# A change to a kernel

A Trainium2 kernel in Tile. Each change is traced through the code before it is run; then its result is given, and at the end why.

## The reference

~~~python
import jax, jax.numpy as jnp
from jax import lax
import numpy as np
D_MODEL = 1024
BATCH = 1
SEQ = 1024
DEPTH = 1
MIX_WIDTH = D_MODEL
ATTN_WIDTH = MIX_WIDTH // 2
ATTN_HEADS = 8
ATTN_HEAD_DIM = ATTN_WIDTH // ATTN_HEADS
DILATED_PATTERNS = ((128, 1), (512, 4), (2048, 16))
ATTN_BLOCK = 128
ATTN_PAD_UNIT = ATTN_BLOCK * 16
HGRN_WIDTH = MIX_WIDTH - ATTN_WIDTH
HGRN_EXPAND = 128
HGRN_HEADS = HGRN_WIDTH // HGRN_EXPAND
HGRN_FDIM = HGRN_EXPAND
HGRN_IDIM = HGRN_WIDTH // HGRN_HEADS
HGRN_CHUNK = 64
D_FF = 2816
CONV_WIDTH = 3
NORM_EPS = 1e-6
IN_SIZES = (ATTN_WIDTH, ATTN_WIDTH, ATTN_WIDTH, HGRN_WIDTH, HGRN_WIDTH, HGRN_WIDTH, HGRN_WIDTH)
IN_TOTAL = sum(IN_SIZES)
IN_SPLITS = [sum(IN_SIZES[:j + 1]) for j in range(len(IN_SIZES) - 1)]
kernel_name = 'hybrid_dilated_attn_hgrn2_convglu'
def rms_norm(x, g):
    xf = x.astype(jnp.float32)
    y = xf * lax.rsqrt(jnp.mean(xf * xf, axis=-1, keepdims=True) + NORM_EPS)
    return (y * g.astype(jnp.float32)).astype(x.dtype)
def dilated_branch(q, k, v, window, dilation):
    B, Sp, H, E = q.shape
    n_keys = window // dilation
    nb = Sp // (dilation * ATTN_BLOCK)
    shape = (B, nb, ATTN_BLOCK, dilation, H, E)
    qb, kb, vb = q.reshape(shape), k.reshape(shape), v.reshape(shape)
    def with_prev(t):
        prev = jnp.pad(t, ((0, 0), (1, 0), (0, 0), (0, 0), (0, 0), (0, 0)))[:, :-1]
        return jnp.concatenate([prev, t], axis=2)
    kw, vw = with_prev(kb), with_prev(vb)
    s = jnp.einsum('bnqrhe,bnkrhe->bnrhqk', qb, kw,
                   preferred_element_type=jnp.float32) * (E ** -0.5)
    qi = jnp.arange(ATTN_BLOCK)[:, None]
    kj = jnp.arange(2 * ATTN_BLOCK)[None, :]
    dist = qi + ATTN_BLOCK - kj
    blk = jnp.arange(nb)[:, None, None]
    valid = (dist >= 0) & (dist <= n_keys) & (blk * ATTN_BLOCK + kj - ATTN_BLOCK >= 0)
    s = jnp.where(valid[None, :, None, None], s, -jnp.inf)
    m = jnp.max(s, axis=-1)
    p = jnp.exp(s - m[..., None])
    l = jnp.sum(p, axis=-1)
    o = jnp.einsum('bnrhqk,bnkrhe->bnqrhe', p.astype(v.dtype), vw,
                   preferred_element_type=jnp.float32).reshape(B, Sp, H, E)
    m = m.transpose(0, 1, 4, 2, 3).reshape(B, Sp, H)
    l = l.transpose(0, 1, 4, 2, 3).reshape(B, Sp, H)
    return o, m, l
def dilated_attention(q, k, v):
    B, S, H, E = q.shape
    Sp = -(-S // ATTN_PAD_UNIT) * ATTN_PAD_UNIT
    pad = ((0, 0), (0, Sp - S), (0, 0), (0, 0))
    q, k, v = jnp.pad(q, pad), jnp.pad(k, pad), jnp.pad(v, pad)
    outs, maxes, sums = [], [], []
    for window, dilation in DILATED_PATTERNS:
        o, m, l = dilated_branch(q, k, v, window, dilation)
        outs.append(o)
        maxes.append(m)
        sums.append(l)
    ms, ls, os_ = jnp.stack(maxes), jnp.stack(sums), jnp.stack(outs)
    w = jnp.exp(ms - jnp.max(ms, axis=0, keepdims=True))
    den = jnp.sum(w * ls, axis=0)
    num = jnp.sum(w[..., None] * os_, axis=0)
    return (num / den[..., None])[:, :S]
def hgrn2_mixer(q, f, i, lb):
    B, S, H, K = q.shape
    V = i.shape[-1]
    C = HGRN_CHUNK
    nc = S // C
    qf = jax.nn.silu(q.astype(jnp.float32))
    forget = lb + (1.0 - lb) * jax.nn.sigmoid(f.astype(jnp.float32))
    key = 1.0 - forget
    log_f = jnp.log(forget)
    iv = i.astype(jnp.float32)
    qf = qf.reshape(B, nc, C, H, K)
    key = key.reshape(B, nc, C, H, K)
    log_f = log_f.reshape(B, nc, C, H, K)
    iv = iv.reshape(B, nc, C, H, V)
    b = jnp.cumsum(log_f, axis=2)
    q_dec = qf * jnp.exp(b)
    k_inv = key * jnp.exp(-b)
    A = jnp.einsum('bnthk,bnshk->bnhts', q_dec, k_inv)
    causal = jnp.tril(jnp.ones((C, C), dtype=bool))
    A = jnp.where(causal, A, 0.0)
    o_intra = jnp.einsum('bnhts,bnshv->bnthv', A, iv)
    b_end = b[:, :, -1]
    k_end = key * jnp.exp(b_end[:, :, None] - b)
    U = jnp.einsum('bnshk,bnshv->bnhkv', k_end, iv)
    decay = jnp.exp(b_end)
    def step(state, xs):
        d, u = xs
        return d[..., None] * state + u, state
    init = jnp.zeros((B, H, K, V), jnp.float32)
    _, states = lax.scan(step, init, (decay.transpose(1, 0, 2, 3), U.transpose(1, 0, 2, 3, 4)))
    states = states.transpose(1, 0, 2, 3, 4)
    o_inter = jnp.einsum('bnthk,bnhkv->bnthv', q_dec, states)
    return (o_intra + o_inter).reshape(B, S, H, V)
def conv_glu(u, w_up, conv_w, conv_b, w_down):
    S = u.shape[1]
    gate, val = jnp.split(u @ w_up, 2, axis=-1)
    gp = jnp.pad(gate, ((0, 0), (CONV_WIDTH - 1, 0), (0, 0)))
    conv = conv_b
    for j in range(CONV_WIDTH):
        conv = conv + conv_w[j] * gp[:, j:j + S]
    return (jax.nn.gelu(conv, approximate=False) * val) @ w_down
def setup_inputs(seed: int = 0) -> dict:
    key = jax.random.key(seed)
    ks = jax.random.split(key, 13)
    f32 = jnp.float32
    nrm = lambda k, shape: jax.random.normal(k, shape, f32)
    return {
        'x': nrm(ks[0], (BATCH, SEQ, D_MODEL)),
        'norm1_g': 1.0 + 0.02 * nrm(ks[1], (DEPTH, D_MODEL)),
        'w_in': nrm(ks[2], (DEPTH, D_MODEL, IN_TOTAL)) * D_MODEL ** -0.5,
        'attn_norm_g': 1.0 + 0.02 * nrm(ks[3], (DEPTH, ATTN_WIDTH)),
        'hgrn_norm_g': 1.0 + 0.02 * nrm(ks[4], (DEPTH, HGRN_WIDTH)),
        'hgrn_lb_logits': 0.1 * nrm(ks[5], (DEPTH + 1, HGRN_WIDTH)),
        'w_out': nrm(ks[6], (DEPTH, MIX_WIDTH, D_MODEL)) * MIX_WIDTH ** -0.5,
        'norm2_g': 1.0 + 0.02 * nrm(ks[7], (DEPTH, D_MODEL)),
        'w_up': nrm(ks[8], (DEPTH, D_MODEL, 2 * D_FF)) * D_MODEL ** -0.5,
        'conv_w': nrm(ks[9], (DEPTH, CONV_WIDTH, D_FF)) * CONV_WIDTH ** -0.5,
        'conv_b': 0.02 * nrm(ks[10], (DEPTH, D_FF)),
        'w_down': nrm(ks[11], (DEPTH, D_FF, D_MODEL)) * D_FF ** -0.5,
        'final_norm_g': 1.0 + 0.02 * nrm(ks[12], (D_MODEL,)),
    }
def reference(x, norm1_g, w_in, attn_norm_g, hgrn_norm_g, hgrn_lb_logits, w_out,
              norm2_g, w_up, conv_w, conv_b, w_down, final_norm_g):
    B, S, _ = x.shape
    lower_bounds = jnp.cumsum(jax.nn.softmax(hgrn_lb_logits.astype(jnp.float32), axis=0), axis=0)
    h = x
    for layer in range(DEPTH):
        u = rms_norm(h, norm1_g[layer])
        proj = u @ w_in[layer]
        aq, ak, av, hq, hf, hi, hg = jnp.split(proj, IN_SPLITS, axis=-1)
        attn = dilated_attention(aq.reshape(B, S, ATTN_HEADS, ATTN_HEAD_DIM),
                                 ak.reshape(B, S, ATTN_HEADS, ATTN_HEAD_DIM),
                                 av.reshape(B, S, ATTN_HEADS, ATTN_HEAD_DIM))
        attn = rms_norm(attn.reshape(B, S, ATTN_WIDTH), attn_norm_g[layer])
        lb = lower_bounds[layer].reshape(HGRN_HEADS, HGRN_FDIM)
        rec = hgrn2_mixer(hq.reshape(B, S, HGRN_HEADS, HGRN_FDIM),
                          hf.reshape(B, S, HGRN_HEADS, HGRN_FDIM),
                          hi.reshape(B, S, HGRN_HEADS, HGRN_IDIM), lb)
        rec = rms_norm(rec, hgrn_norm_g[layer].reshape(HGRN_HEADS, HGRN_IDIM))
        rec = rec * jax.nn.silu(hg.astype(jnp.float32).reshape(B, S, HGRN_HEADS, HGRN_IDIM))
        mixed = jnp.concatenate([attn.astype(jnp.float32), rec.reshape(B, S, HGRN_WIDTH)], axis=-1)
        h = h + mixed.astype(h.dtype) @ w_out[layer]
        u = rms_norm(h, norm2_g[layer])
        h = h + conv_glu(u, w_up[layer], conv_w[layer], conv_b[layer], w_down[layer]).astype(h.dtype)
    return rms_norm(h, final_norm_g)
_drawn_inputs = setup_inputs
def setup_inputs(seed=0):
    import zlib
    import numpy as np
    out = dict(_drawn_inputs(seed))
    spreads = {}
    factors = {'attn_norm_g': 4.947,
     'hgrn_norm_g': 8.0,
     'hgrn_lb_logits': 8.0,
     'norm2_g': 4.371,
     'conv_b': 6.374,
     'final_norm_g': 2.895}
    for name, (base, spread) in spreads.items():
        noise = np.random.default_rng([zlib.crc32(name.encode()), seed]).standard_normal(out[name].shape)
        drawn = base * np.exp(spread * noise) if base else spread * noise
        out[name] = __import__('jax').numpy.asarray(drawn.astype(out[name].dtype))
    for name, factor in factors.items():
        out[name] = (out[name] * factor).astype(out[name].dtype)
    return out
~~~

## The kernel

This version passes the check below. Parts that the changes do not touch are left out, as marked.

~~~python
import math
from contextlib import ExitStack
from itertools import islice
import concourse.bass as bass
import concourse.tile as tile
from concourse import mybir
from concourse._compat import with_exitstack
from concourse.masks import make_identity
F32 = mybir.dt.float32
F32R = mybir.dt.float32r
I32 = mybir.dt.int32
AF = mybir.ActivationFunctionType
ALU = mybir.AluOpType
PSUM = bass.MemoryType.PSUM
P = 128
SEQ = 1024
DM = 1024
NCT = DM // P
H2 = 512
NH = 8
DH = 64
NG = 4
NFF = 22
EPS = 1e-6
KS = 4
NPAIR = 10
BIG = 1e30
V_G1 = 0
V_AG = 8
V_HG = 12
V_LB = 16
V_G2 = 24
V_CW = 32
V_CB = V_CW + 3 * NFF
V_GF = V_CB + NFF
V_N = V_GF + 8
def f32(ap):
    return ap.bitcast(F32)
class Ring:
    def __init__(self, nc, pool, plan, tag="w", raws=5, depth=5, low=None):
        self.nc, self.pool, self.tag = nc, pool, tag
        self.RAWS, self.DEPTH, self.low = raws, depth, low or nc.gpsimd
        self.plan, self.at, self.live, self.n = list(plan), 0, {}, 0
        self.raws = 0
        self.aside = {}
        self.on_vector = ()
        self.order = self.pin = lambda ins: ins
        self.high = nc.scalar.copy
    def raw(self, src=None):
        t = self.pool.tile([P, H2], F32, tag=f"raw{self.tag}", name=f"raw{self.tag}{self.raws}", bufs=self.RAWS)
        self.raws += 1
        if src is not None:
            t = t[:, : src.shape[-1]]
            self.order(self.nc.sync.dma_start(t, src))
        return t
    def fill(self, count=99):
        while count and self.at < len(self.plan):
# ... lines 58 to 68 left out
            else:
                self.n += 1
                hi = self.pool.tile([P, H2], F32R, tag=f"{self.tag}hi", name=f"{self.tag}hi{i}", bufs=self.DEPTH)
                lo = self.pool.tile([P, H2], F32R, tag=f"{self.tag}lo", name=f"{self.tag}lo{i}", bufs=self.DEPTH)
# ... lines 73 to 76 left out
    def get(self, key):
        return self.live[key]
    def done(self, key):
        del self.live[key]
        self.n -= key not in self.aside
        self.fill()
class Mix:
    def __init__(self, nc, w):
        self.nc, self.w, self.g1 = nc, w, None
    def part(self, i):
        return self.w[:, H2 * i : H2 * (i + 1)]
    def a11(self, ring):
        self.g0, self.v0, self.v1 = (ring.raw(self.part(i)) for i in range(3))
        return self.g0
    def s1(self, ring):
        self.s = ring.raw()
        self.nc.vector.tensor_add(self.s, self.v0, self.v1)
        self.nc.vector.tensor_sub(self.v0, self.g0, self.v0)
        return self.s
    def s2(self, ring):
        self.nc.vector.tensor_sub(self.s, self.s, self.g0)
        return self.s
    def s3(self, ring):
        return self.v0
    def a12(self, ring):
        if self.g1 is None:
            self.g1 = ring.raw(self.part(3))
        return self.g1
    def s4(self, ring):
        self.nc.vector.tensor_sub(self.s, self.a12(ring), self.s)
        return self.s
    def a22(self, ring):
        return self.v1
class DownMix:
    def __init__(self, nc, pool, w, k, s, t, r, order):
        self.nc, self.pool, self.w, self.k, self.order = nc, pool, w, k, order
        self.s, self.t, self.r = s, t, r
    def load(self, f, i, t):
        self.order(self.nc.sync.dma_start(t, self.w[2 * self.k + f, :, i * H2 : (i + 1) * H2]))
        return t
    def a22(self, ring):
        self.s = self.load(1, 1, self.s)
        return self.s
    def s1(self, ring):
        self.load(0, 1, self.t)
        self.nc.vector.tensor_add(self.s, self.t, self.s)
        return self.s
    def a11(self, ring):
        self.load(0, 0, self.r)
        return self.r
    def s3(self, ring):
        self.nc.vector.tensor_sub(self.t, self.r, self.t)
        return self.t
    def s2(self, ring):
        self.nc.vector.tensor_sub(self.s, self.s, self.r)
        return self.s
    def a12(self, ring):
        self.load(1, 0, self.r)
        return self.r
    def s4(self, ring):
        self.nc.vector.tensor_sub(self.s, self.r, self.s)
        return self.s
class Fill:
    def __init__(self):
        self.q, self.credit = [], 0.0
    def add(self, *gens):
        self.q += gens
    def run(self, us=1e9):
        self.credit += us
        while self.q and self.credit > 0:
            c = next(self.q[0], None)
            if c is None:
                self.q.pop(0)
            else:
                self.credit -= c
        if us > 1e6:
            self.credit = 0.0
@with_exitstack
def hybrid_kernel(ctx: ExitStack, tc: tile.TileContext, xT, w_qk, w_tok, w_hg, w_out, w_up,
                  w_down, vecs, amask, hmask, out):
    nc = tc.nc
    PE, DVE, ACT, POOL = nc.tensor, nc.vector, nc.scalar, nc.gpsimd
    ctx.enter_context(tc.manual_schedule(engines={mybir.EngineType.PE}))
    def pool(name, side, **kw):
        return tc.tile_pool(name=name, bufs=1, side=side, reuse_waits="tile", **kw)
    cpool = ctx.enter_context(pool("const", "left"))
    ringp = ctx.enter_context(pool("ring", "left"))
    vec = cpool.tile([P, V_N], F32, name="vec")
    nc.scalar.dma_start(vec, vecs)
    ACT.preload_act_table_set("natural_log_exp_and_others")
    ones_r = cpool.tile([P, P], F32R, name="ones")
    ones = f32(ones_r)
    lb = cpool.tile([P, 96], F32, name="lb")
    epool = ctx.enter_context(pool("eps", "right"))
    eps_ = epool.tile([P, 120], F32, name="eps")
# ... lines 172 to 174 left out
    ident = rv.tile([P, P], F32, name="ident")
    R1T = rv.tile([P, P], F32, name="R1T")
    DVE.memset(ones, 1.0)
    DVE.memset(eps_[:, 0:64], EPS)
    DVE.memset(eps_[:, 64:120], 1.5)
    make_identity(nc, ident)
    halves = [slice(0, H2), slice(H2, SEQ)]
    plan = []
    def want(key, src):
        plan.append(((key, 0), src[:, 0:H2]))
        plan.append(((key, 1), src[:, H2 : 2 * H2]))
    def want_tok(key, g):
        for i in range(4):
            plan.append(((key, i), w_tok[g, i // 2, :, (i % 2) * H2 : (i % 2 + 1) * H2]))
    def want_iv(i):
        def piece(c):
            def load(ring):
                t = ring.raw()
                w = w_tok[2:4, c // 4, :, (c % 4) * 256 : (c % 4 + 1) * 256]
                ring.order(nc.sync.dma_start(t.rearrange("p (g n) -> p g n", g=2), w.rearrange("g p n -> p g n")))
                return t
            return load
        for c in range(NCT):
            plan.append(((("iv", i), c), piece(c)))
    def want_hg(kind, h):
        want((kind, h), w_hg[4 * {"hq": 0, "hf": 1, "hg": 2}[kind] + h])
# ... lines 201 to 215 left out
    HG = [(x, h, hf, hf == 1) for h in range(2) for x in ("hf", "hq", "hg") for hf in range(2)]
    HG += [(x, h, 0, True) for h in (2, 3) for x in ("hf", "hq")]
    HG += [("hg", 2, hf, hf == 1) for hf in range(2)]
    HG += [(x, 2, 1, True) for x in ("hf", "hq")]
    HG += [("hg", 3, hf, hf == 1) for hf in range(2)]
    HG += [(x, 3, 1, True) for x in ("hf", "hq")]
    for x, h, hf, last in HG:
        if last:
            want_hg(x, h)
    def out_order(hf, d):
        order = [(p, e) for p in range(2) for e in (d, d + 1)]
        return sorted(order, key=lambda x: x[1]) if (hf, d) == (0, 0) else order
    for hf in range(2):
        for d in range(0, NCT, 2):
            for part, e in out_order(hf, d):
                plan.append(((("out", hf, e), part), w_out[e, :, part * H2 : (part + 1) * H2]))
    def part(f, i):
        return w_up[f, :, H2 * i : H2 * (i + 1)]
    for f in range(NFF):
        if f < 2:
            plan += [((x, f), part(f, i)) for x, i in (("a11", 0), ("a12", 3), ("a21", 1), ("a22", 2))]
        else:
            m = Mix(nc, w_up[f])
            xs = ("a11", "a12", "s1", "s2", "s3", "s4", "a22") if f == 2 else ("a11", "s1", "s2", "s3", "a12", "s4", "a22")
            plan += [((x, f), getattr(m, x)) for x in xs]
    ring = Ring(nc, ringp, plan)
    ring.on_vector = [("qk", 0), ("qk", 1), "V0"]
    def col(j):
        return vec[:, j : j + 1]
    def rstd(y, t, ss, inv):
        ACT.activation(t, ss, AF.Ln, bias=epst, scale=inv)
        ACT.activation(y, t, AF.Exp, scale=-0.5)
        ACT.activation(t, y, AF.Square)
        DVE.scalar_tensor_tensor(t, ss, EPS / inv, t, op0=ALU.add, op1=ALU.mult)
        ACT.activation(t, t, AF.Identity, bias=onehalf, scale=-0.5 * inv)
        DVE.tensor_mul(y, t, y)
        return y
    def rstd_part(y, t, ss, inv):
        ACT.activation(t, ss, AF.Ln, bias=epst, scale=inv)
        ACT.activation(y, t, AF.Exp, scale=-0.5)
        ACT.activation(t, y, AF.Square)
        DVE.scalar_tensor_tensor(t, ss, EPS / inv, t, op0=ALU.add, op1=ALU.mult)
        DVE.scalar_tensor_tensor(y, t, -3.0 / inv, y, op0=ALU.add, op1=ALU.mult)
        return y
    def parts_of(x, tile):
        hi, lo = tile("hi"), tile("lo")
        ACT.copy(hi, x)
        DVE.tensor_sub(lo, x, f32(hi))
        return hi, lo
    def sum_parts(ps, parts):
        for i, x in enumerate(parts):
            PE.matmul(ps, ones_r, x, start=(i == 0), stop=(i == len(parts) - 1))
    def rtile(name, dt=F32):
        return rv.tile([P, H2], dt, tag="r", name=name, bufs=8)
    def vtile(shape, dt, name):
        return rv.tile(shape, dt, tag="v", name=name, bufs=2)
    u_cm = pool("u", "left")
    up_ = u_cm.__enter__()
    uhi = up_.tile([P, NCT, SEQ], F32R, name="uhi")
    ulo = up_.tile([P, NCT, SEQ], F32R, name="ulo")
    R1 = up_.tile([P, SEQ], F32, name="R1")
    ps1_cm = pool("ps1", "left", space=PSUM)
    ps1 = ps1_cm.__enter__()
    def bank(tag, name):
        return ps1.tile([P, H2], F32, tag=tag, name=name, bufs=2)
    at_cm = pool("at", "right")
    at = at_cm.__enter__()
    TB = 3
    def aside(i):
        return tuple(at.tile([P, H2], F32R, tag=x, name=f"{x}w{i}", bufs=TB) for x in ("th", "tl"))
# ... lines 286 to 288 left out
    def busy(n):
        for _ in range(n):
            PE.matmul(warm[:, :P], ones, ones, start=True, stop=True)
    busy(8)
    between = {(("qk", 0), 0, 0): (4, 1), (("qk", 0), 0, 1): (2, 0)}
    pin = tc.keep_in_program_order
    xts = {hf: vtile([P, NCT, H2], F32, f"xt{hf}") for hf in range(2)}
    def load_x(hf, c):
        pin(nc.sync.dma_start(xts[hf][:, c], xT[c, :, halves[hf]]))
    sums = {}
    def scale_x(hf, c):
        t = halves[hf]
        x = xts[hf][:, c]
        pin(ACT.mul(uhi[:, c, t], x, col(V_G1 + c)))
        pin(DVE.scalar_tensor_tensor(ulo[:, c, t], x, col(V_G1 + c), f32(uhi[:, c, t]), op0=ALU.mult, op1=ALU.subtract))
    squares = {}
    def square_x(hf, c, order=lambda ins: ins):
        sq = squares[hf, c] = rtile(f"sq{hf}_{c}")
        order(ACT.activation(sq, xts[hf][:, c], AF.Square))
    def sum_x(hf, c, order=lambda ins: ins):
        if c == 1:
            sums[hf] = squares[hf, 0]
        order(DVE.tensor_add(sums[hf], sums[hf], squares[hf, c]))
    def rms1(hf):
        ss = bank("t", f"ss{hf}")
        PE.matmul(ss, ones, sums[hf], start=True, stop=True)
        st = bank("t", f"sst{hf}")
        for i in range(4):
            PE.matmul(st[:, i : i + 1], sums[hf][:, i * P : (i + 1) * P], ones[:, 0:1], start=True, stop=True)
        rstd(R1[:, halves[hf]], rtile(f"rt{hf}"), ss, 1.0 / DM)
        tm = rv.tile([P, 64], F32, name=f"rst{hf}")
        rstd(R1T[:, 4 * hf : 4 * hf + 4], tm[:, 0:4], st[:, 0:4], 1.0 / DM)
    ring.order = ring.pin = pin
    load_x(0, 0)
# ... lines 323 to 339 left out
    for c in range(NCT):
        load_x(1, c)
        scale_x(1, c)
        if c < 4:
            square_x(0, 4 + c, pin)
            sum_x(0, 4 + c, pin)
    ring.order = ring.pin = lambda ins: ins
    def dense(key, hf, evac, last, tag="mm"):
        t = halves[hf]
        ps = bank(tag, f"p{key}{hf}".translate({ord(x): "_" for x in "(', )"}))
        for c in range(NCT):
            hi, lo = ring.get((key, c // 4))
            s = slice((c % 4) * P, (c % 4 + 1) * P)
            b = between.get((key, hf, c), (0, 0))
            PE.matmul(ps, hi[:, s], uhi[:, c, t], start=(c == 0), stop=False)
# ... lines 355 to 362 left out
    def tok(key, t, evac, last, tag="mm"):
        ps = bank(tag, f"p{key}_{t}")
        tk = slice(t * P, (t + 1) * P)
        for c in range(NCT):
            hi, lo = ring.get((key, c // 2))
            s = slice((c % 2) * 256, (c % 2 + 1) * 256)
            PE.matmul(ps[:, :256], uhi[:, c, tk], hi[:, s], start=(c == 0), stop=False)
            PE.matmul(ps[:, :256], uhi[:, c, tk], lo[:, s], start=False, stop=False)
# ... lines 371 to 375 left out
    def two(kind, i, evac):
        key = f"{kind}_{i}"
        for e in range(2):
            o = bank("mm", f"p{key}_{e}")[:, :256]
            tk = slice((2 * i + e) * P, (2 * i + e + 1) * P)
            for c in range(NCT):
                hi, lo = ring.get((key, c // 2))
                s = slice((c % 2) * 256, (c % 2 + 1) * 256)
                PE.matmul(o, uhi[:, c, tk], hi[:, s], start=(c == 0), stop=False)
                PE.matmul(o, uhi[:, c, tk], lo[:, s], start=False, stop=False)
# ... lines 386 to 390 left out
    def tok_pair(i, evac, lag=2):
        ps = {}
        for k in range(NCT + lag):
            for e in range(2):
# ... lines 395 to 399 left out
                hi, lo = ring.get((("iv", i), c))
                tk = slice((2 * i + e) * P, (2 * i + e + 1) * P)
                PE.matmul(ps[e], uhi[:, c, tk], hi, start=(c == 0), stop=False)
                PE.matmul(ps[e], uhi[:, c, tk], lo, start=False, stop=False)
# ... lines 404 to 413 left out
    if True:
        mask = at.tile([P, SEQ], F32, name="mask")
        nc.sync.dma_start(mask, amask)
        NQ = 2
        kls = []
        for i in range(NQ):
            kl = at.tile([P, SEQ], F32R, name=f"kl{i}")
            POOL.memset(f32(kl[64:128]), 0.0)
            kls.append(kl)
        for v, n, inv in ((V_AG, 4, 1.0 / 512), (V_HG, 4, 1.0 / P), (V_G2, 8, 1.0 / DM), (V_GF, 8, 1.0 / DM)):
            pin(POOL.tensor_scalar(vec[:, v : v + n], vec[:, v : v + n], -0.5 * inv, 0.0, op0=ALU.mult, op1=ALU.add))
        qk = {}
        def qk_half(h, hf, last, tag="mm"):
            t = halves[hf]
            def evac(ps):
                if hf == 0:
                    qk[h] = (at.tile([P, SEQ], F32R, tag="qs", name=f"qs{h}", bufs=NQ),
                             at.tile([P, SEQ], F32R, tag="kh", name=f"kh{h}", bufs=NQ), kls[h % NQ])
                qs, kh, kl = qk[h]
                x = at.tile([P, H2], F32, tag="x", name=f"x{h}_{hf}")
                DVE.tensor_mul(x, ps, R1[:, t])
                ACT.mul(qs[0:64, t], x[0:64], DH ** -0.5)
                ACT.copy(kh[64:128, t], x[64:128])
                (ACT.copy if h < 2 else DVE.tensor_copy)(kh[0:64, t], x[64:128])
                DVE.scalar_tensor_tensor(qs[64:128, t], x[0:64], DH ** -0.5, f32(qs[0:64, t]),
                                         op0=ALU.mult, op1=ALU.subtract)
                DVE.tensor_sub(kl[0:64, t], x[64:128], f32(kh[64:128, t]))
            return dense(("qk", h), hf, evac, last, tag)
        def qk_block(h):
            return [qk_half(h, 0, False), qk_half(h, 1, True)]
        def v_evac(g):
            def evac(t, ps):
                if g not in vs:
                    vs[g] = vtile([P, 8, 4, P], F32R, f"v{g}")
                dst = vs[g][:, t]
                src = ps[:, :256].rearrange("p (h e) -> p h e", h=4)
                ACT.mul(dst[:, :, 0:64], src, R1T[:, t : t + 1])
                DVE.scalar_tensor_tensor(dst[:, :, 64:128], src, R1T[:, t : t + 1], f32(dst[:, :, 0:64]),
                                         op0=ALU.mult, op1=ALU.subtract)
            return evac
        def score_steps(h, j):
            Ps = []
            qs, kh, kl = qk[h]
            for i in range(2):
                qb = 2 * j + i
                n = (qb + 1) * P
                Pt = at.tile([P, (5 + i + 2 * (j % 2)) * P], F32, tag=f"P{j % 2}{i}", name=f"P{h}_{qb}")
                st = at.tile([P, 16], F32, tag="st", name=f"st{h}_{qb}", bufs=8)
                Ps.append(Pt)
                for k0 in range(0, n, H2):
                    w = min(n, k0 + H2) - k0
                    S = bank("s", f"S{h}_{qb}_{k0}")
                    q = qs[:, qb * P : (qb + 1) * P]
                    PE.matmul(S[:, :w], q, kh[:, k0 : k0 + w], start=True, stop=False)
                    PE.matmul(S[:, :w], q, kl[:, k0 : k0 + w], start=False, stop=True)
                    m = SEQ - n + k0
                    DVE.tensor_tensor_reduce(Pt[:, k0 : k0 + w], S[:, :w], mask[:, m : m + w], -1.0, BIG * 3,
                                             op0=ALU.add, op1=ALU.min, accum_out=st[:, k0 // H2 : k0 // H2 + 1])
                    if k0 + w == n:
                        if k0:
                            DVE.tensor_tensor(st[:, 0:1], st[:, 0:1], st[:, 1:2], op=ALU.min)
                        ACT.activation(Pt[:, :n], Pt[:, :n], AF.Exp, bias=st[:, 0:1], scale=-1.0, accum_out=st[:, 2:3])
                        DVE.reciprocal(st[:, 3:4], st[:, 2:3])
                        for s0 in range(0, n, H2):
                            e = Pt[:, s0 : min(n, s0 + H2)]
                            POOL.tensor_scalar(e, e, st[:, 3:4], 1.0, op0=ALU.mult, op1=ALU.mult)
                    yield Ps
        pending = []
        def value_steps(h, j, Ps):
            A, B = Ps
            O = bank("o", f"O{h}_{j}")
            V = vs[h // 4]
            parts = {}
            def tr(i):
                T = bank("t", f"T{h}_{j}_{i}")
                last = i == j
                k0, k1 = slice(2 * i * P, (2 * i + 1) * P), slice((2 * i + 1) * P, (2 * i + 2) * P)
                PE.transpose(T[:, 0:128], A[:, k0], ident)
                PE.transpose(T[:, 128:256], B[:, k0], ident)
                if not last:
                    PE.transpose(T[:, 256:384], A[:, k1], ident)
                    PE.transpose(T[:, 384:512], B[:, k1], ident)
                    n = 512
                else:
                    PE.transpose(T[:, 256:384], B[:, k1], ident)
                    n = 384
                th = at.tile([P, H2], F32R, tag="th", name=f"th{h}_{j}_{i}", bufs=TB)
                tl = at.tile([P, H2], F32R, tag="tl", name=f"tl{h}_{j}_{i}", bufs=TB)
                ACT.copy(th[:, :n], T[:, :n])
                DVE.tensor_sub(tl[:, :n], T[:, :n], f32(th[:, :n]))
                parts[i] = th, tl
            def pv(i):
                th, tl = parts.pop(i)
                last = i == j
                v0, v1 = V[:, 2 * i, h % 4, :], V[:, 2 * i + 1, h % 4, :]
                PE.matmul(O[:, 0:256], v0, th[:, 0:256], start=(i == 0), stop=False)
                PE.matmul(O[:, 0:256], v0, tl[:, 0:256], start=False, stop=False)
                o_, m_ = (O[:, 0:256], slice(256, 512)) if not last else (O[:, 128:256], slice(256, 384))
                PE.matmul(o_, v1, th[:, m_], start=False, stop=False)
                PE.matmul(o_, v1, tl[:, m_], start=False, stop=last)
            def end():
                ot = at.tile([64, 256], F32, tag="ot", name=f"ot{h}_{j}", bufs=2)
                ACT.copy(ot, O[64:128, 0:256])
                r0 = 64 * (h % 2)
                pin(DVE.tensor_add(raw[h // 2, j // 2][r0 : r0 + 64, (j % 2) * 256 : (j % 2 + 1) * 256], O[0:64, 0:256], ot))
# ... lines 519 to 526 left out
        def late_pv():
            pv, i, end = pending.pop(0)
            pv(i)
            if end:
                ends.append(end)
        def late_ends():
            while ends:
                ends.pop(0)()
        def iv_evac(t, ps):
            nonlocal iv
            if iv is None:
                iv = vtile([P, 8, 512], F32, "iv")
            ACT.mul(iv[:, t], ps, R1T[:, t : t + 1])
# ... lines 540 to 555 left out
        for c in range(NCT):
            square_x(1, c)
            if c:
                sum_x(1, c)
        fill.add(*v0[:3])
        fill.run()
        ring.on_vector = [(x, h) for x in ("hf", "hq", "hg") for h in range(NG)]
        ring.on_vector += [(("out", 1, d), i) for d in range(NCT) for i in range(2)]
        for Ps in score_steps(0, 0):
            pass
        fill.add(v0[3])
        fill.run()
        rms1(1)
        for c in range(4):
            for hf in range(2):
                raw[c, hf] = rtile(f"raw_{c}_{hf}")
        fill.add(v0[4])
        fill.run()
        ivs = [tok_pair(i, iv_evac) for i in range(4)]
# ... lines 575 to 586 left out
        for h in range(NH):
            fill.add(*beside[h])
            for j in range(4):
                nxt = (h, j + 1) if j < 3 else (h + 1, 0)
# ... lines 591 to 597 left out
                if (h, j) == (NH - 1, 3):
                    fill.run(1.6)
                while True:
                    got = next(sc, None)
                    nPs = got or nPs
# ... lines 603 to 623 left out
    attn_lo = mix.tile([P, 4, SEQ], F32R, name="attn_lo")
    rec_hi0 = mix.tile([P, 4, H2], F32R, name="rec_hi0")
    def gtile(name, dt=F32):
        return mix.tile([P, H2], dt, tag="g", name=name, bufs=4)
    attn_hi = vtile([P, 4, SEQ], F32R, "attn_hi")
    rec_hi = [rec_hi0, None]
    rec_lo = {}
    with pool("hg", "right") as hg:
        hm = hg.tile([P, P], I32, name="hm")
        nc.sync.dma_start(hm, hmask)
        def ht(tag, nm, bufs=1):
            return hg.tile([P, H2], F32, tag=tag, name=nm, bufs=bufs)
        def sigmoid(dst, src):
            ACT.activation(dst, src, AF.Exp, scale=-1.0)
            ACT.activation(dst, dst, AF.Ln, bias=1.0)
            ACT.activation(dst, dst, AF.Exp, scale=-1.0)
        gate = {}
        def f_half(h, hf, last):
            def evac(ps):
                nm = f"{h}_{hf}"
                A, B = ht("A", "A" + nm, 2), ht("B", "B" + nm, 2)
                DVE.tensor_mul(A, ps, R1[:, halves[hf]])
                DVE.tensor_scalar_max(A, A, -40.0)
                sigmoid(A, A)
                DVE.tensor_scalar(B, A, lb[:, 2 * NG + h : 2 * NG + h + 1], lb[:, NG + h : NG + h + 1],
                                  op0=ALU.mult, op1=ALU.add)
                ACT.activation(A, A, AF.Ln, bias=lb[:, h : h + 1], scale=lb[:, NG + h : NG + h + 1])
                gate[h, hf] = [A, B]
            return dense(("hf", h), hf, evac, last)
        def q_half(h, hf, last):
            def evac(ps):
                nm = f"{h}_{hf}"
                E, F = ht("E", "E" + nm, 2), ht("F", "F" + nm)
                DVE.tensor_mul(E, ps, R1[:, halves[hf]])
                DVE.tensor_scalar_max(F, E, -40.0)
                sigmoid(F, F)
                DVE.tensor_mul(E, E, F)
                gate[h, hf].append(E)
            return dense(("hq", h), hf, evac, last)
        G = {}
        def g_half(h, hf, last):
            def evac(ps):
                nm = f"{h}_{hf}"
                g_, F = gtile("G" + nm) if h < 2 else rtile("G" + nm), ht("F", "Fg" + nm)
                DVE.tensor_mul(g_, ps, R1[:, halves[hf]])
                DVE.tensor_scalar_max(F, g_, -40.0)
                sigmoid(F, F)
                POOL.tensor_mul(g_, g_, F)
                G[h, hf] = g_
            return dense(("hg", h), hf, evac, last)
        def attn_norm(hf):
            t = halves[hf]
            acc, s2 = gtile(f"asq{hf}"), gtile(f"asq{hf}_s")
            ACT.activation(acc, raw[0, hf], AF.Square)
            for c in range(1, 4):
                ACT.activation(s2, raw[c, hf], AF.Square)
                DVE.tensor_add(acc, acc, s2)
            yield
            ss = bank("t", f"ass{hf}")
            PE.matmul(ss, ones, acc, start=True, stop=True)
            R = rstd_part(acc, s2, ss, 1.0 / 512)
            yield
            for c in range(4):
                if c == 2:
                    yield
                a = raw[c, hf]
                DVE.scalar_tensor_tensor(a, a, col(V_AG + c), R, op0=ALU.mult, op1=ALU.mult)
                ACT.copy(attn_hi[:, c, t], a)
                DVE.tensor_sub(attn_lo[:, c, t], a, f32(attn_hi[:, c, t]))
            yield
        lg = vec[:, V_LB : V_LB + 2 * NG]
        tm = hg.tile([P, NG], F32, name="lb_m")
        e01 = hg.tile([P, 2 * NG], F32, name="lb_e")
        DVE.tensor_tensor(tm, lg[:, 0:NG], lg[:, NG : 2 * NG], op=ALU.max)
        DVE.tensor_sub(e01[:, 0:NG], lg[:, 0:NG], tm)
        DVE.tensor_sub(e01[:, NG : 2 * NG], lg[:, NG : 2 * NG], tm)
        ACT.activation(e01, e01, AF.Exp)
        DVE.tensor_add(tm, e01[:, 0:NG], e01[:, NG : 2 * NG])
        DVE.reciprocal(tm, tm)
        DVE.tensor_mul(lb[:, 0:NG], e01[:, 0:NG], tm)
        DVE.tensor_scalar(lb[:, NG : 2 * NG], lb[:, 0:NG], -1.0, 1.0, op0=ALU.mult, op1=ALU.add)
        DVE.tensor_scalar(lb[:, 2 * NG : 3 * NG], lb[:, 0:NG], 1.0, -1.0, op0=ALU.mult, op1=ALU.add)
        AT = hg.tile([P, 4, P], F32, name="AT")
        POOL.memset(AT, 0.0)
        state = {}
        def recur(h, hf):
            A, B, E = gate.pop((h, hf))
            nm = f"{h}_{hf}"
            C = ht("C", "C" + nm)
            C3 = C.rearrange("p (c t) -> p c t", c=4)
            for c in range(4):
                s = slice(c * P, (c + 1) * P)
                DVE.tensor_tensor_scan(C[:, s], ones, A[:, s], 0.0, op0=ALU.mult, op1=ALU.add)
            sm = hg.tile([P, 12], F32, tag="sm", name=f"sm{nm}", bufs=2)
            DVE.tensor_copy(sm[:, 0:4], C3[:, :, 63])
            DVE.tensor_copy(sm[:, 4:8], C3[:, :, 127])
            DVE.tensor_sub(sm[:, 8:12], sm[:, 4:8], sm[:, 0:4])
            ex = hg.tile([P, 12], F32, tag="ex", name=f"ex{nm}", bufs=2)
            order = tc.keep_in_program_order if (h, hf) == (3, 1) else lambda ins: ins
            order(ACT.activation(ex, sm, AF.Exp))
            A3 = A.rearrange("p (c t) -> p c t", c=4)
            DVE.tensor_sub(A3, C3, sm[:, 0:4].unsqueeze(2).to_broadcast([P, 4, P]))
            order(ACT.activation(C, A, AF.Exp))
            order(ACT.activation(A, A, AF.Exp, scale=-1.0))
            DVE.tensor_mul(E, E, C)
            DVE.tensor_mul(B, B, A)
            yield
            psA = bank("s", f"psA{nm}")
            psK = bank("t", f"psK{nm}")
            for c in range(4):
                s = slice(c * P, (c + 1) * P)
                PE.transpose(psK[:, s], B[:, s], ident)
            for c in range(4):
                s, s1, s2 = slice(c * P, (c + 1) * P), slice(c * P, c * P + 64), slice(c * P + 64, (c + 1) * P)
                PE.matmul(psA[0:64, s], B[:, s1], E[:, s], start=True, stop=True)
                PE.matmul(psA[64:128, s], B[:, s2], E[:, s2].unsqueeze(1).to_broadcast([P, 2, 64]), start=True, stop=True)
            kT = ht("kT", f"kT{nm}")
            ACT.copy(kT, psK)
            pA3 = psA.rearrange("p (c t) -> p c t", c=4)
            DVE.copy_predicated(AT, hm.unsqueeze(1).to_broadcast([P, 4, P]), pA3)
            yield
            psU = bank("s", f"psU{nm}")
            n = 3 if hf else 4
            for c in range(n):
                s = slice(c * P, (c + 1) * P)
                PE.matmul(psU[:, s], kT[:, s], iv[:, 4 * hf + c, h * P : (h + 1) * P], start=True, stop=True)
            U = ht("rs_m", f"U{nm}").rearrange("p (c t) -> p c t", c=4)
            DVE.tensor_mul(U[:, :n], psU[:, : n * P].rearrange("p (c v) -> p c v", c=n),
                           ex[:, 8 : 8 + n].unsqueeze(2).to_broadcast([P, n, P]))
            st = ht("rs_y", f"st{nm}").rearrange("p (c t) -> p c t", c=4)
            if hf:
                DVE.scalar_tensor_tensor(U[:, 0], state[h], ex[:, 4:5], U[:, 0], op0=ALU.mult, op1=ALU.add)
                DVE.tensor_scalar_mul(st[:, 0], state[h], ex[:, 0:1])
            for c in range(1, 4):
                if c < n:
                    DVE.scalar_tensor_tensor(U[:, c], U[:, c - 1], ex[:, 4 + c : 5 + c], U[:, c], op0=ALU.mult, op1=ALU.add)
                DVE.tensor_scalar_mul(st[:, c], U[:, c - 1], ex[:, c : c + 1])
            if hf == 0:
                state[h] = hg.tile([P, P], F32, tag="carry", name=f"carry{h}", bufs=2)
                POOL.tensor_copy(state[h], U[:, 3])
            yield
            psO = bank("o", f"psO{nm}")
            for c in range(4):
                s = slice(c * P, (c + 1) * P)
                no_state = hf == 0 and c == 0
                PE.matmul(psO[:, s], AT[:, c], iv[:, 4 * hf + c, h * P : (h + 1) * P], start=True, stop=no_state)
                if not no_state:
                    PE.matmul(psO[:, s], E[:, s], st[:, c], start=False, stop=True)
            sq, ss = ht("rs_m", f"hsq{nm}"), hg.tile([P, 12], F32, tag="sm", name=f"hss{nm}", bufs=2)
            for c in range(4):
                s = slice(c * P, (c + 1) * P)
                ACT.activation(sq[:, s], psO[:, s], AF.Square, accum_out=ss[:, c : c + 1])
            R = rstd_part(ss[:, 4:8], ss[:, 8:12], ss[:, 0:4], 1.0 / P)
            on = ht("rs_y", f"on{nm}")
            DVE.tensor_mul(on.rearrange("p (c v) -> p c v", c=4), psO.rearrange("p (c v) -> p c v", c=4),
                           R.unsqueeze(2).to_broadcast([P, 4, P]))
            yield
            psT = bank("t", f"psT{nm}")
            for c in range(4):
                s = slice(c * P, (c + 1) * P)
                PE.transpose(psT[:, s], on[:, s], ident)
            g_ = G[h, hf]
# ... lines 786 to 788 left out
        def split_rec(hf):
            if hf == 1:
                rec_hi[1] = vtile([P, 4, H2], F32R, "rec_hi1")
            for h in range(NG):
                g_ = G.pop((h, hf))
                rec_lo[h, hf] = (gtile if hf else rtile)(f"rl{h}_{hf}", F32R)
                ACT.copy(rec_hi[hf][:, h], g_)
                DVE.tensor_sub(rec_lo[h, hf], g_, f32(rec_hi[hf][:, h]))
        def weave(chain, us, n, other=None, skip=0):
            for i, _ in enumerate(chain):
                fill.run(us / n)
                if other and i >= skip:
                    next(other, None)
            fill.run()
        half = {"hf": f_half, "hq": q_half, "hg": g_half}
        fill.add(*[half[x](h, hf, last) for x, h, hf, last in HG])
        place = {x[:3]: i + 1 for i, x in enumerate(HG)}
        steps = []
        def rec_steps(h, hf):
            chain = iter(())
            def first():
                nonlocal chain
                chain = recur(h, hf)
                next(chain)
            yield first
            while True:
                yield lambda: next(chain, None)
        for n, (h, hf) in enumerate(((0, 0), (0, 1), (1, 0), (1, 1), (2, 0), (3, 0), (2, 1), (3, 1))):
            at = 4.5 + 3 * n + 0.5 * (n in (0, 7))
            start = at - 1.1 if n == 7 else place["hq", h, hf]
            steps += zip((start, at, at + 1, at + 2.2, at + 3.7), rec_steps(h, hf))
        for hf in range(2):
            norm = attn_norm(hf)
            steps += [(6.75 * hf + x, lambda norm=norm: next(norm, None)) for x in (0.25, 2.25, 3.25, 4.25)]
        steps.sort(key=lambda x: x[0])
        done = 0
        fill.run(0.1)
        def play(end):
            nonlocal done
            while steps and steps[0][0] < end:
                at, f = steps.pop(0)
                fill.run(5.2 * (at - done))
                done = at
                f()
            fill.run(5.2 * (end - done))
            done = end
# ... lines 835 to 839 left out
        h_ = hp.tile([P, NCT, SEQ], F32, name="h")
        op_cm = pool("op", "left")
        op = op_cm.__enter__()
        def otile(tag, name, bufs, dt=F32):
            return op.tile([P, H2], dt, tag=tag, name=name, bufs=bufs)
        accs = {}
        def out_pair(hf, d0):
            t = halves[hf]
            ps, xr = {}, {}
            for part, d in out_order(hf, d0):
# ... lines 850 to 855 left out
                for c in range(4):
                    s = slice(c * P, (c + 1) * P)
                    if part == 0:
                        mhi, mlo = attn_hi[:, c, t], attn_lo[:, c, t]
                    else:
                        mhi, mlo = rec_hi[hf][:, c], rec_lo[c, hf]
# ... lines 862 to 867 left out
                if part == 1:
                    DVE.tensor_add(h_[:, d, t], ps[d], xr[d])
                    sq = None if d == 0 else otile("w", f"sq2_{hf}_{d}", 1)
                    if d == 0:
                        accs[hf] = otile("q", f"acc{hf}", 1)
                        ACT.activation(accs[hf], h_[:, d, t], AF.Square)
                    else:
# ... lines 875 to 877 left out
                        else:
                            DVE.tensor_add(sq, accs[hf], sq)
                            accs[hf] = parts_of(sq, lambda x: otile("cv", f"acc{x}{hf}", 2, F32R))
        fill.add(*[out_pair(0, d) for d in range(0, NCT, 2)])
        play(len(HG) + 0.2)
        split_rec(0)
# ... lines 884 to 888 left out
    def norm2(hf):
        t = halves[hf]
        ss = bank("t", f"ss2_{hf}")
        sum_parts(ss, accs[hf])
        yield
        if hf:
            y, tt = otile("cv", "r2y_1", 2), otile("w", "r2t_1", 1)
        else:
            y, tt = (n2p.tile([P, H2], F32, name=f"r2{x}_0") for x in "yt")
        R = rstd_part(y, tt, ss, 1.0 / DM)
        for c in range(NCT):
            if hf:
                uf = uf1[c] = atile(f"uf2_1_{c}")
            else:
                uf = n2p.tile([P, H2], F32, tag="uf", name=f"uf2_0_{c}", bufs=2)
# ... lines 904 to 908 left out
    def operand(hf, n, tag):
        hi = u2p[hf].tile([P, n, H2], F32R, tag=tag + "h", name=f"{tag}h{hf}")
        lo = u2p[hf].tile([P, n, H2], F32R, tag=tag + "l", name=f"{tag}l{hf}")
        return [(hi[:, c], lo[:, c]) for c in range(n)]
    u2p = [u2_cm[0].__enter__()]
    u2[0] = operand(0, NCT, "b1")
    fill.add(*[out_pair(1, d) for d in range(0, NCT, 2)])
    fill.run(6.0)
    with pool("n2", "left") as n2p:
# ... lines 918 to 924 left out
    T = {x: operand(1, KS, f"T{x}") for x in (1, 2, 3)}
    OPS = ("B11", "B21", "B22", "T1", "T2", "T3", "T4")
    dram_cm = tc.tile_pool(name="acts", bufs=1, space=bass.MemoryType.DRAM)
    dram = dram_cm.__enter__()
    spill = {(x, k): dram.tile([P, H2], F32, name=f"sp{x}_{k}") for k in range(NPAIR) for x in OPS}
    spill |= {(f, hf): dram.tile([P, H2], F32, name=f"sp_{f}_{hf}") for f in range(2) for hf in range(2)}
# ... lines 931 to 933 left out
    def atile(name, dt=F32):
        return ff.tile([P, H2], dt, tag="a", name=name, bufs=10)
    ring.on_vector = ["s1", "s2", "s3", "s4"] + [(x, f) for x in ("a11", "a12", "a21", "a22") for f in range(2)]
    ring.aside["a12", 1] = lambda i: tuple(atile(f"{x}w{i}", F32R) for x in ("ahi", "alo"))
    ring.fill()
    def prod(ps, key, rhs, start, stop, last):
        hi, lo = ring.get(key)
        for n, (bhi, blo) in enumerate(rhs):
            s = slice(n * P, (n + 1) * P)
            PE.matmul(ps, hi[:, s], bhi, start=(start and n == 0), stop=False)
            PE.matmul(ps, hi[:, s], blo, start=False, stop=False)
            PE.matmul(ps, lo[:, s], bhi, start=False, stop=(stop and n == len(rhs) - 1))
        if last:
            ring.done(key)
    def plain(f, which, hf, last, ps):
        for i, x in enumerate(("a11", "a12") if which == "g" else ("a21", "a22")):
            prod(ps, (x, f), u2[hf][i * KS : (i + 1) * KS], i == 0, i == 1, last)
    gates, acts = {}, {}
    def out_dma(key, x, order=lambda ins: ins):
        order(nc.scalar.dma_start(spill[key], x))
    def conv(f, hf, g, src, val, order=lambda ins: ins):
        gates[hf] = g
        cv = otile("cv", f"cv{f}_{hf}", 2)
        order(ACT.activation(cv, src, AF.Identity, bias=col(V_CB + f), scale=col(V_CW + 2 * NFF + f)))
        def tap(j, dst, x):
            DVE.scalar_tensor_tensor(dst, x, col(V_CW + j * NFF + f), dst, op0=ALU.mult, op1=ALU.add)
        tap(1, cv[:, 1:], g[:, : H2 - 1])
        tap(0, cv[:, 2:], g[:, : H2 - 2])
# ... lines 962 to 967 left out
        if f < 2:
            out_dma((f, hf), a)
    def pair_sums(k, order=lambda ins: ins):
        fa, fb = 2 * k + 2, 2 * k + 3
        a11, a12, a21, a22 = (acts.pop(x) for x in ((fa, 0), (fa, 1), (fb, 0), (fb, 1)))
        for key, x in (("B11", a11), ("B21", a21), ("B22", a22)):
            out_dma((key, k), x, order)
        t1, t2, t4 = (atile(f"t{x}_{k}") for x in (1, 2, 4))
        for key, x, a, b in (("T1", t1, a12, a11), ("T2", t2, a22, t1), ("T3", a12, a22, a12), ("T4", t4, a21, t2)):
            order(DVE.tensor_sub(x, a, b))
            out_dma((key, k), x, order)
            yield
    def gate(f, hf, pg):
        g = otile("g", f"g{f}_{hf}", 2)
        ACT.copy(g, pg)
        return g
    def plain_conv(f, hf, g, pv):
        conv(f, hf, g, g, lambda: pv)
    def split(pair, x):
        ACT.copy(pair[0], x)
        DVE.tensor_sub(pair[1], x, f32(pair[0]))
    uf1 = {}
    def sum_123(c):
        x12, x22 = uf1[c], uf1[KS + c]
        t3 = otile("wq"[c % 2], f"t3_{c}", 1)
        DVE.tensor_sub(t3, x22, x12)
        for part in b11[c]:
            DVE.tensor_sub(x12, x12, f32(part))
        split(T[1][c], x12)
        split(T[3][c], t3)
        DVE.tensor_sub(x22, x22, x12)
        split(T[2][c], x22)
    def sum_4(c):
        x12, x22 = uf1[c], uf1[KS + c]
        hi, lo = b21[c]
        DVE.tensor_sub(x12, f32(hi), x22)
        DVE.tensor_add(x12, x12, f32(lo))
# ... lines 1005 to 1017 left out
    for which in "gv":
        plain(0, which, 1, True, q0[which])
    plain_conv(0, 1, gate(0, 1, q0["g"]), q0["v"])
    p1 = {("g", 0): p1, ("g", 1): bank("o", "p1g1")}
    plain(1, "g", 1, True, p1["g", 1])
    g1 = [gate(1, hf, p1["g", hf]) for hf in range(2)]
    for hf in range(2):
# ... lines 1025 to 1029 left out
    def last_sums():
        for c in range(KS):
            sum_4(c)
            if c % 2:
                yield
        for c in range(KS):
            split(T[4][c], uf1[c])
        yield
    ps1_cm.__exit__(None, None, None)
    with pool("ps2", "left", space=PSUM) as ps2:
        def bank2(name):
            return ps2.tile([P, H2], F32, tag="u", name=name, bufs=8)
        def up(f, sums):
            terms = {1: ("a11", b11), 2: ("a12", b21), 3: ("s4", b22), 4: ("a22", T[4]), 5: ("s1", T[1]),
                     6: ("s2", T[2]), 7: ("s3", T[3])}
            ps = {}
            u, v, w = otile("q", f"u{f}", 1), otile("g", f"v{f}", 2), otile("w", f"w{f}", 1)
            g0 = otile("g", f"g{f}", 2)
            for i in (1, 2, 5, 6, 7, 3, 4) if f == 2 else (1, 5, 6, 7, 2, 3, 4):
                x, rhs = terms[i]
                ps[i] = bank2(f"p{i}_{f}")
                prod(ps[i], (x, f), rhs, True, True, True)
                next(sums, None)
                if i == 1:
# ... lines 1054 to 1064 left out
                elif i == 3:
                    DVE.tensor_add(v, ps[3], v)
            def end(order=lambda ins: ins):
                def val0():
                    order(DVE.tensor_add(u, ps[4], u))
                    return u
                conv(f, 0, g0, g0, val0, order)
                conv(f, 1, v, v, lambda: w, order)
            for _ in sums:
                pass
# ... lines 1075 to 1086 left out
        X_ = dx.tile([P, 6, H2], F32, name="x")
        W01 = dx.tile([P, 8, H2], F32R, name="w01")
        STAGES = (("a22", "T4"), ("s1", "T1"), ("a11", "B11"), ("s3", "T3"), ("s2", "T2"), ("a12", "B21"),
                  ("s4", "B22"))
        r21, r11 = ([dw.tile([P, H2], F32, tag=x, name=f"{x}_{n}", bufs=NPAIR) for n in range(NPAIR)] for x in ("r21", "r11"))
        r22 = [dw.tile([P, H2], F32, tag="r22", name=f"r22_{n}", bufs=NPAIR) for n in range(NPAIR)]
# ... lines 1093 to 1095 left out
        for n, (key, _) in enumerate(first):
            ring.aside[key] = lambda i, n=n: (W01[:, 2 * n], W01[:, 2 * n + 1])
        pairs = [(x, y, k) for x, y in STAGES for k in range(NPAIR)]
        ring.plan += [((("dn", x), k), getattr(mixes[k], x)) for x, _, k in pairs[:-NPAIR]] + first
# ... lines 1100 to 1103 left out
        for key, _ in acts01[0] + acts01[1]:
            feed.aside[key] = lambda i: tuple(atile(f"{x}{i}", F32R) for x in ("ahi", "alo"))
        ring.low = DVE
        ring.order = feed.order = tc.keep_in_program_order
# ... lines 1108 to 1115 left out
        X = [None] * KS
        late = []
        def h_at(i, j, d):
            return h_[:, KS * i + d, halves[j]]
        def add(i, j, d, x):
            DVE.tensor_add(h_at(i, j, d), x, h_at(i, j, d))
        def down_block(d, t, name):
            w = t.stop - t.start
            hf = t.start // H2
            a = slice(t.start % H2, t.start % H2 + w)
            s = slice((d % 4) * P, (d % 4 + 1) * P)
            ps = bank2(name)
            for f in range(2):
# ... lines 1129 to 1133 left out
            DVE.tensor_add(h_[:, d, t], ps[:, :w], h_[:, d, t])
        pieces = [slice(0, 512), slice(512, 768), slice(768, 1024)]
        facc = {}
        def final(k):
            t = pieces[k]
            w = t.stop - t.start
            ss = bank2(f"ssf{k}")
            if k == 2:
                for i in range(4):
                    PE.matmul(ss[:, :w], ones, facc[k][i], start=(i == 0), stop=(i == 3))
            else:
                sum_parts(ss[:, :w], facc[k])
# ... lines 1146 to 1182 left out
                def ttile(tag, name, bufs, dt=F32):
                    return otile(tags[tag][0], name, tags[tag][1], dt)
# ... lines 1185 to 1219 left out
        def ttile(tag, name, bufs, dt=F32):
            return tp.tile([P, H2], dt, tag=tag, name=name, bufs=bufs)
# ... lines 1222 to 1232 left out
_ARGS = ["xT", "w_qk", "w_tok", "w_hg", "w_out", "w_up", "w_down", "vecs", "amask", "hmask"]
# ... lines 1234 to 1239 left out
    def blocks(w, n):
        return c(w.reshape(8, P, n, P).transpose(2, 1, 0, 3)).reshape(n, P, 1024)
# ... lines 1242 to 1260 left out
def kernel(**inputs):
# ... lines 1262 to 1269 left out
    for name in _ARGS:
        v = lay[name]
        arrays[f"in_{name}_dram"] = v
        args.append(nc.dram_tensor(f"in_{name}_dram", v.shape, _mybir.dt.from_np(v.dtype), kind="ExternalInput").ap())
    args.append(nc.dram_tensor("out_0_dram", (8, P, SEQ), F32, kind="ExternalOutput").ap())
# ... lines 1275 to 1280 left out
~~~

## The check

Each version is built for the chip and then run in the instruction-level simulator with its race detector on. The run must end, and the outputs must be finite and agree with the reference within bounds. A version can fail by a data race, a semaphore race, a deadlock, NaN or inf, wrong values, a read of memory that it has not written, or a refusal by the build. The simulator fills memory that was never written with NaN and refuses most reads of bytes that still belong to an earlier tile. Tile gives a tile its slot at its first write; tiles of one tag take their slots in the order in which the code first writes them, while other ready work may be reordered; a deadlock over slots is found when the kernel is built.

## Change 1, to the kernel above

~~~diff
--- before.py
+++ after.py
@@ -460,15 +460,16 @@
                 Pt = at.tile([P, (5 + i + 2 * (j % 2)) * P], F32, tag=f"P{j % 2}{i}", name=f"P{h}_{qb}")
                 st = at.tile([P, 16], F32, tag="st", name=f"st{h}_{qb}", bufs=8)
                 Ps.append(Pt)
-                for k0 in range(0, n, H2):
-                    w = min(n, k0 + H2) - k0
+                cut = 320 if n == 640 else H2
+                for k0 in range(0, n, cut):
+                    w = min(n, k0 + cut) - k0
                     S = bank("s", f"S{h}_{qb}_{k0}")
                     q = qs[:, qb * P : (qb + 1) * P]
                     PE.matmul(S[:, :w], q, kh[:, k0 : k0 + w], start=True, stop=False)
                     PE.matmul(S[:, :w], q, kl[:, k0 : k0 + w], start=False, stop=True)
                     m = SEQ - n + k0
                     DVE.tensor_tensor_reduce(Pt[:, k0 : k0 + w], S[:, :w], mask[:, m : m + w], -1.0, BIG * 3,
-                                             op0=ALU.add, op1=ALU.min, accum_out=st[:, k0 // H2 : k0 // H2 + 1])
+                                             op0=ALU.add, op1=ALU.min, accum_out=st[:, k0 // cut : k0 // cut + 1])
                     if k0 + w == n:
                         if k0:
                             DVE.tensor_tensor(st[:, 0:1], st[:, 0:1], st[:, 1:2], op=ALU.min)
@@ -734,9 +735,8 @@
                 s = slice(c * P, (c + 1) * P)
                 PE.transpose(psK[:, s], B[:, s], ident)
             for c in range(4):
-                s, s1, s2 = slice(c * P, (c + 1) * P), slice(c * P, c * P + 64), slice(c * P + 64, (c + 1) * P)
-                PE.matmul(psA[0:64, s], B[:, s1], E[:, s], start=True, stop=True)
-                PE.matmul(psA[64:128, s], B[:, s2], E[:, s2].unsqueeze(1).to_broadcast([P, 2, 64]), start=True, stop=True)
+                s = slice(c * P, (c + 1) * P)
+                PE.matmul(psA[:, s], B[:, s], E[:, s], start=True, stop=True)
             kT = ht("kT", f"kT{nm}")
             ACT.copy(kT, psK)
             pA3 = psA.rearrange("p (c t) -> p c t", c=4)
~~~

### Trace

1. The diff, in order.
 - Hunk 1, `score_steps`: the key-block width becomes `cut`, 320 when `n == 640` and 512 otherwise. It touches `S` (tag "s"), slices of `kh`, `kl`, `mask` and `Pt`, and the accumulator columns `st[:, 0:2]`.
 - Hunk 2, `recur`: per chunk, two matmuls into `psA[0:64, s]` and `psA[64:128, s]` become one into `psA[:, s]`. It touches the PSUM bank of `psA` and reads all of `B[:, s]` and `E[:, s]`.

2. Hunk 1, trips.
 - qb=0 has n=128, so one trip with w=128.
 - qb=4 has n=640: k0=0 gives w=320 and m=384, mask 384:704. k0=320 gives w=320 and m=704, mask 704:1024. Before, the widths were 512 and 128, so there are still two trips and two `yield`s.
 - qb=7 has n=1024, with trips of 512 and 512 unchanged.
 - `Pt` for qb=4 has j=2, i=0, so (5+0+0)*128 = 640 columns, exactly filled.

3. Does the accumulator index stay right? 0//320 = 0 and 320//320 = 1. Both columns are written before `DVE.tensor_tensor(st[:, 0:1], st[:, 0:1], st[:, 1:2], op=ALU.min)`, which runs when 320+320 == 640. The minimum over both pieces covers the same 640 values. The later loop `range(0, n, H2)` over `Pt` only scales columns already written.

4. Banks: 320 fp32 are 1280 bytes, inside one 2 KiB bank. Each trip takes a fresh "s" tile, two trips as before, so the order of slots is unchanged. The first matmul has `start=True` over the same columns that the second accumulates. Hunk 1 closes.

5. Hunk 2, shape and writes. `B[:, s]` is 128 by 128, the full stationary width. The output is 128 partitions by 128 fp32 columns, 512 bytes, and four chunks fill one bank. Every element is written with `start=True`, and nothing accumulates later, so clearing the bank's bits for a next chunk harms no sum. All of `B` and `E` were written by `DVE.tensor_mul(B, B, A)` and `DVE.tensor_mul(E, E, C)`. No unwritten byte is read.

6. Which values change? Rows are source positions and columns are query positions. Rows 0:64 are the same as before. Rows 64:128 with columns 64:128 held `E[:, s2]`, also the same. Only rows 64:128 with columns 0:64 differ: the broadcast put `E[:, s2]` there, and now `E` of the first half stands there. These are future keys for early queries, which the causal mask must discard. The printed lines do not show `hmask`'s contents, but the old block there was a duplicate without meaning, so the passing code cannot select it.

7. How large is the new block? `DVE.tensor_sub(A3, C3, sm[:, 0:4]...)` recentres at position 63. C = exp(b_t - b_63) goes into `E`, and exp(b_63 - b_s) goes into `B`. For t=0 and s=127 the product carries exp(b_0 - b_127), minus 127 summed log forgets. The old columns paired s≥64 only with t≥64, which bounded the span at about 63 steps.

8. Numbers from the inputs. Projection f is about unit normal, and the mean of log sigmoid(f) is about -0.81. The bound logits are 0.1*8 = 0.8 wide, so their difference is about 1.13 wide over 512 channels. The smallest lower bounds are near 0.03 to 0.05, and the mean log forget there is about -0.74. Over 127 steps that makes about 94, with a spread of roughly 5 between chunks. With 8 chunks and several such channels, 95 to 100 is expected somewhere. fp32 ends at exp(88.7). The factors key and silu(q) take off only a few units. Half spans are near 47, so `E` and `B` stay finite alone; their product in the PE does not.

9. Does anything bound it? `tensor_scalar_max(A, A, -40.0)` limits f before the sigmoid only. No clamp on the cumulative sum C is printed. So psA's lower left block receives inf, and NaN where opposite infinities meet.

10. Does the inf reach the output? `DVE.copy_predicated(AT, hm..., pA3)` leaves zeros of `AT` at masked places, so a selecting copy keeps `AT` finite. The inf therefore stands in PSUM and is read by VectorE as an operand. Whether the simulator objects to a nonfinite intermediate is not settled by the code. The failure list, however, counts NaN or inf. The removed broadcast cost an extra matmul per chunk and filled that block with bounded values, a cost that makes sense only if the block must be both written and finite.

11. Ordering: the same engines touch `psA` through Tile-tracked accesses, and the tile's users are unchanged, so no race appears. Hunk 1 is sound. The ranked fault is the overflow of step 8, data dependent but likely with these inputs. The remaining doubt is whether a masked inf is tolerated. The forecast is a nonfinite value from the new psA matmul.

Verdict before the run: it produces NaN or inf (chance of passing: 17 in 100).

### Result

The version produced NaN or inf.

~~~text
NonfiniteError: psA0_0_4061 has 382 nonfinite elements, 0.5828857421875%
~~~

## Trying a fix

Steps 8 to 10 found it. `psA0_0` is head 0, half 0; its 382 nonfinite elements are 0.58288574 percent of the bank's 128 by 512. Repair can leave the future-key block uncomputed and unread, keeping the dropped duplicate out; `AT` already holds zeros there.

~~~diff
--- before.py
+++ after.py
@@ -736,10 +736,13 @@
                 PE.transpose(psK[:, s], B[:, s], ident)
             for c in range(4):
-                s = slice(c * P, (c + 1) * P)
-                PE.matmul(psA[:, s], B[:, s], E[:, s], start=True, stop=True)
+                s, s1, s2 = slice(c * P, (c + 1) * P), slice(c * P, c * P + 64), slice(c * P + 64, (c + 1) * P)
+                PE.matmul(psA[0:64, s1], B[:, s1], E[:, s1], start=True, stop=True)
+                PE.matmul(psA[:, s2], B[:, s], E[:, s2], start=True, stop=True)
             kT = ht("kT", f"kT{nm}")
             ACT.copy(kT, psK)
             pA3 = psA.rearrange("p (c t) -> p c t", c=4)
-            DVE.copy_predicated(AT, hm.unsqueeze(1).to_broadcast([P, 4, P]), pA3)
+            DVE.copy_predicated(AT[0:64], hm[0:64].unsqueeze(1).to_broadcast([64, 4, P]), pA3[0:64])
+            DVE.copy_predicated(AT[64:128, :, 64:128], hm[64:128, 64:128].unsqueeze(1).to_broadcast([64, 4, 64]),
+                                pA3[64:128, :, 64:128])
             yield
             psU = bank("s", f"psU{nm}")
~~~

The three remaining blocks hold the same products as the passing kernel, so no early query meets a late key. The matmuls still stream 128 columns per chunk. Bank bits are cleared more than once, but nothing accumulates. The new risk is that the lower left of `psA` stays unwritten; the two copies avoid reading it. A refusal of the sliced predicated copy, or a fault hidden in hunk 1, remains possible but unlikely. Chance of passing: 86 in 100.

The patched version passed the check.

The run confirms that the kernel passes without the late-key, early-query block; the patched version was not run on a chip. The patch cures the fault: the block is neither computed nor read. It gives up the single matmul per chunk, now two, and splits one predicated copy in two. The two edits, like hunk 1, were never tested alone. No other printed place shows the same slip.

## Why change 1 failed

A decay-factored score is sure to stay finite only where the growing span of its exponents stays within fp32: finite factors do not make a finite product. The rule comes from the recentring at position 63, which bounds `E` and `B` singly and not across the two halves. Before the change, source rows 64:128 met only `E[:, s2]`, repeated twice, so no growing span passed 63 steps. No clamp on the cumulative sum is printed.

On a chip, not run, harm is unlikely. The passing kernel puts meaningless values in the same block, so the mask must discard them, and `DVE.copy_predicated` selects rather than multiplies. The objection is the checker's.

The trace in hindsight. The forecast before the first run was right. Steps 7 and 8 decided it: 127 × 0.74 = 93.98, above 88.7, while half spans give about 47 each. The result settles the doubt of step 10: a nonfinite value in PSUM that an instruction reads is refused even where the mask would drop it. Step 6 inferred the mask from the duplicate block because `hmask`'s contents are not printed. The patched version supports the inference: it leaves `AT` at its zeros there, whatever the mask holds, and passes. It also keeps the `cut` edit, as steps 2 to 4 found it sound. The last inference of step 10 went too far: the removed broadcast does not show that the block must be both written and finite. That holds only while one predicated copy reads all of `psA`; the patched version leaves the block unwritten, does not read it, and passes.

To carry over. When a change merges block matmuls of a decay-factored score, compute the largest exponent of every newly formed pair, masked ones included, because finite factors can overflow in their product and the check refuses a nonfinite value in PSUM that an instruction reads, even where the mask would drop it.
